# Redistributing which probability units of the first attention are transposed on VectorE and which on TensorE

A Trainium2 kernel in raw Bass, reviewed for correctness before it was run.

## The reference

~~~python
import jax, jax.numpy as jnp
from jax import lax
import numpy as np
D_MODEL = 1024
BATCH = 1
SEQ = 512
DEPTH = 1
GRID_W = 64
NA_WIDTH = D_MODEL // 2
NA_HEADS = 8
NA_HEAD_DIM = NA_WIDTH // NA_HEADS
WIN_ROWS_MAX = 8
WIN_COLS = 16
POOL_WIDTH = D_MODEL - NA_WIDTH
POOL_WINDOWS = (2, 4, 8, 16)
POOL_GROUPS = len(POOL_WINDOWS)
POOL_GROUP_DIM = POOL_WIDTH // POOL_GROUPS
MIX_WIDTH = NA_WIDTH + POOL_WIDTH
IN_WIDTH = 3 * NA_WIDTH + POOL_WIDTH
D_FF = -(-8 * D_MODEL // (3 * 256)) * 256
EPS = 1e-6
def rms_norm(x, g):
    xf = x.astype(jnp.float32)
    y = xf * lax.rsqrt(jnp.mean(xf * xf, axis=-1, keepdims=True) + EPS)
    return (y * g.astype(jnp.float32)).astype(x.dtype)
def neighbourhood_attention(q, k, v, rpb):
    B, T, H, Dh = q.shape
    rows = T // GRID_W
    wr = min(WIN_ROWS_MAX, rows)
    q = q.reshape(B, rows, GRID_W, H, Dh)
    k = k.reshape(B, rows, GRID_W, H, Dh)
    v = v.reshape(B, rows, GRID_W, H, Dh)
    row_start = jnp.clip(jnp.arange(rows) - wr // 2, 0, rows - wr)
    cols = jnp.arange(GRID_W)
    col_idx = jnp.clip(cols - WIN_COLS // 2, 0, GRID_W - WIN_COLS)[:, None] + jnp.arange(WIN_COLS)
    col_rel = col_idx - cols[:, None] + (WIN_COLS - 1)
    rpb_cols = rpb.astype(jnp.float32)[:, :, col_rel]
    scale = Dh ** -0.5
    def one_row(r):
        rs = row_start[r]
        kb = lax.dynamic_slice_in_dim(k, rs, wr, axis=1)
        vb = lax.dynamic_slice_in_dim(v, rs, wr, axis=1)
        kg = kb[:, :, col_idx]
        vg = vb[:, :, col_idx]
        qr = lax.dynamic_index_in_dim(q, r, axis=1, keepdims=False)
        row_rel = rs + jnp.arange(wr) - r + (WIN_ROWS_MAX - 1)
        bias = jnp.transpose(rpb_cols[:, row_rel], (0, 2, 1, 3))
        s = jnp.einsum('bqhd,bwqkhd->bhqwk', qr, kg,
                       preferred_element_type=jnp.float32) * scale + bias[None]
        p = jax.nn.softmax(s.reshape(B, H, GRID_W, wr * WIN_COLS), axis=-1)
        p = p.reshape(B, H, GRID_W, wr, WIN_COLS).astype(v.dtype)
        return jnp.einsum('bhqwk,bwqkhd->bqhd', p, vg)
    out = lax.map(one_row, jnp.arange(rows))
    return jnp.moveaxis(out, 0, 1).reshape(B, T, H * Dh)
def multiscale_pool(u, w_pool, pool_scale):
    B, T, C = u.shape
    uf = u.astype(jnp.float32)
    csum = jnp.concatenate([jnp.zeros((B, 1, C), jnp.float32), jnp.cumsum(uf, axis=1)], axis=1)
    t = jnp.arange(T)
    outs = []
    for g, w in enumerate(POOL_WINDOWS):
        sl = slice(g * POOL_GROUP_DIM, (g + 1) * POOL_GROUP_DIM)
        lo = jnp.clip(t - w // 2, 0, T)
        hi = jnp.clip(t + w // 2, 0, T)
        cg = csum[:, :, sl]
        mean = (cg[:, hi] - cg[:, lo]) / (hi - lo).astype(jnp.float32)[:, None]
        outs.append(mean - uf[:, :, sl])
    d = jnp.stack(outs, axis=2).astype(u.dtype)
    y = jnp.einsum('btgc,gcd->btgd', d, w_pool).reshape(B, T, C)
    return y * pool_scale
def first_inputs(seed: int = 0) -> dict:
    key = jax.random.key(seed)
    ks = jax.random.split(key, 14)
    f32 = jnp.float32
    nrm = lambda k, shape, fan_in: jax.random.normal(k, shape, f32) * fan_in ** -0.5
    gain = lambda k, shape: 1.0 + 0.02 * jax.random.normal(k, shape, f32)
    return {
        "x": jax.random.normal(ks[0], (BATCH, SEQ, D_MODEL), f32),
        "norm1_g": gain(ks[1], (DEPTH, D_MODEL)),
        "w_in": nrm(ks[2], (DEPTH, D_MODEL, IN_WIDTH), D_MODEL),
        "q_norm_g": gain(ks[3], (DEPTH, NA_HEAD_DIM)),
        "k_norm_g": gain(ks[4], (DEPTH, NA_HEAD_DIM)),
        "rpb": 0.1 * jax.random.normal(ks[5], (DEPTH, NA_HEADS, 2 * WIN_ROWS_MAX - 1, 2 * WIN_COLS - 1), f32),
        "w_pool": nrm(ks[6], (DEPTH, POOL_GROUPS, POOL_GROUP_DIM, POOL_GROUP_DIM), POOL_GROUP_DIM),
        "pool_scale": gain(ks[7], (DEPTH, POOL_WIDTH)),
        "w_out": nrm(ks[8], (DEPTH, MIX_WIDTH, D_MODEL), MIX_WIDTH),
        "norm2_g": gain(ks[9], (DEPTH, D_MODEL)),
        "w_gate": nrm(ks[10], (DEPTH, D_MODEL, D_FF), D_MODEL),
        "w_up": nrm(ks[11], (DEPTH, D_MODEL, D_FF), D_MODEL),
        "w_down": nrm(ks[12], (DEPTH, D_FF, D_MODEL), D_FF),
    }
def first_block(x, norm1_g, w_in, q_norm_g, k_norm_g, rpb, w_pool, pool_scale, w_out,
              norm2_g, w_gate, w_up, w_down):
    B, T, _ = x.shape
    for l in range(DEPTH):
        h = rms_norm(x, norm1_g[l])
        proj = h @ w_in[l]
        q = proj[..., :NA_WIDTH].reshape(B, T, NA_HEADS, NA_HEAD_DIM)
        k = proj[..., NA_WIDTH:2 * NA_WIDTH].reshape(B, T, NA_HEADS, NA_HEAD_DIM)
        v = proj[..., 2 * NA_WIDTH:3 * NA_WIDTH].reshape(B, T, NA_HEADS, NA_HEAD_DIM)
        u = proj[..., 3 * NA_WIDTH:]
        q = rms_norm(q, q_norm_g[l])
        k = rms_norm(k, k_norm_g[l])
        a = neighbourhood_attention(q, k, v, rpb[l])
        p = multiscale_pool(u, w_pool[l], pool_scale[l])
        x = x + jnp.concatenate([a, p], axis=-1) @ w_out[l]
        h2 = rms_norm(x, norm2_g[l])
        x = x + (jax.nn.silu(h2 @ w_gate[l]) * (h2 @ w_up[l])) @ w_down[l]
    return x
HEAD_DIM = 64
N_HEADS = 8
N_KV_HEADS = 2
GROUP = N_HEADS // N_KV_HEADS
WINDOW = 128
BLOCK = 128
ATTN_SCALE = HEAD_DIM ** -0.5
ATTN_WIDTH = N_HEADS * HEAD_DIM
KV_WIDTH = N_KV_HEADS * HEAD_DIM
CONV_GROUPS = 8
CONV_WIDTH = CONV_GROUPS * 64
CONV_K = 3
IN_WIDTH_2 = ATTN_WIDTH + 2 * KV_WIDTH + 3 * CONV_WIDTH + 2 * D_MODEL
D_FF_2 = 2816
FFN_CONV_K = 3
NORM_EPS = 1e-5
def rms_norm_2(x, g):
    xf = x.astype(jnp.float32)
    y = xf * lax.rsqrt(jnp.mean(xf * xf, axis=-1, keepdims=True) + NORM_EPS)
    return (y * g.astype(jnp.float32)).astype(x.dtype)
def causal_depthwise_conv(x, w):
    k_width, ch = w.shape
    return lax.conv_general_dilated(
        x, w[:, None, :].astype(x.dtype), window_strides=(1,), padding=((k_width - 1, 0),),
        dimension_numbers=("NWC", "WIO", "NWC"), feature_group_count=ch)
def sliding_window_attention(q, k, v, sinks):
    b, s, _ = q.shape
    nb = s // BLOCK
    q = q.reshape(b, nb, BLOCK, N_KV_HEADS, GROUP, HEAD_DIM)
    k = k.reshape(b, nb, BLOCK, N_KV_HEADS, HEAD_DIM)
    v = v.reshape(b, nb, BLOCK, N_KV_HEADS, HEAD_DIM)
    def with_prev(t):
        prev = jnp.pad(t, ((0, 0), (1, 0), (0, 0), (0, 0), (0, 0)))[:, :-1]
        return jnp.concatenate([prev, t], axis=2)
    kw, vw = with_prev(k), with_prev(v)
    scores = jnp.einsum("bnqhgd,bnkhd->bnhgqk", q, kw).astype(jnp.float32) * ATTN_SCALE
    qi = jnp.arange(BLOCK)[:, None]
    kj = jnp.arange(2 * BLOCK)[None, :]
    dist = qi + BLOCK - kj
    band = (dist >= 0) & (dist < WINDOW)
    real = (jnp.arange(nb)[:, None, None] > 0) | (kj[None] >= BLOCK)
    mask = band[None] & real
    scores = jnp.where(mask[None, :, None, None], scores, -jnp.inf)
    sink = jnp.broadcast_to(sinks.astype(jnp.float32).reshape(1, 1, N_KV_HEADS, GROUP, 1, 1),
                            scores.shape[:-1] + (1,))
    probs = jax.nn.softmax(jnp.concatenate([scores, sink], axis=-1), axis=-1)[..., :-1]
    out = jnp.einsum("bnhgqk,bnkhd->bnqhgd", probs.astype(v.dtype), vw)
    return out.reshape(b, s, ATTN_WIDTH)
def second_inputs(seed: int = 0) -> dict:
    key = jax.random.key(seed)
    ks = jax.random.split(key, 16)
    f32 = jnp.float32
    def nrm(k, shape, scale):
        return jax.random.normal(k, shape, f32) * scale
    return {
        "x": nrm(ks[0], (BATCH, SEQ, D_MODEL), 1.0),
        "mix_norm": 1.0 + nrm(ks[1], (DEPTH, D_MODEL), 0.02),
        "w_in": nrm(ks[2], (DEPTH, D_MODEL, IN_WIDTH_2), D_MODEL ** -0.5),
        "b_in": nrm(ks[3], (DEPTH, IN_WIDTH_2), 0.02),
        "sinks": nrm(ks[4], (DEPTH, N_HEADS), 0.5),
        "conv_w": nrm(ks[5], (DEPTH, CONV_K, CONV_WIDTH), CONV_K ** -0.5),
        "w_attn_branch": nrm(ks[6], (DEPTH, ATTN_WIDTH, D_MODEL), ATTN_WIDTH ** -0.5),
        "w_conv_branch": nrm(ks[7], (DEPTH, CONV_WIDTH, D_MODEL), CONV_WIDTH ** -0.5),
        "w_out": nrm(ks[8], (DEPTH, D_MODEL, D_MODEL), D_MODEL ** -0.5),
        "ffn_norm": 1.0 + nrm(ks[9], (DEPTH, D_MODEL), 0.02),
        "w_up": nrm(ks[10], (DEPTH, D_MODEL, 2 * D_FF_2), D_MODEL ** -0.5),
        "ffn_conv_w": nrm(ks[11], (DEPTH, FFN_CONV_K, 2 * D_FF_2), FFN_CONV_K ** -0.5),
        "w_down": nrm(ks[12], (DEPTH, D_FF_2, D_MODEL), D_FF_2 ** -0.5),
        "final_norm": 1.0 + nrm(ks[13], (D_MODEL,), 0.02),
    }
def second_block(x, mix_norm, w_in, b_in, sinks, conv_w, w_attn_branch, w_conv_branch, w_out,
              ffn_norm, w_up, ffn_conv_w, w_down, final_norm):
    h = x
    splits = np.cumsum([ATTN_WIDTH, KV_WIDTH, KV_WIDTH, CONV_WIDTH, CONV_WIDTH, CONV_WIDTH, D_MODEL])
    for l in range(DEPTH):
        xn = rms_norm_2(h, mix_norm[l])
        proj = jnp.einsum("bsd,dp->bsp", xn, w_in[l]) + b_in[l]
        q, k, v, cb, cc, cx, ga, gc = jnp.split(proj, splits, axis=-1)
        attn = sliding_window_attention(q, k, v, sinks[l])
        conv = cb * causal_depthwise_conv(cc * cx, conv_w[l])
        merged = (jax.nn.sigmoid(ga) * jnp.einsum("bsc,cd->bsd", attn, w_attn_branch[l])
                  + jax.nn.sigmoid(gc) * jnp.einsum("bsc,cd->bsd", conv, w_conv_branch[l]))
        h = h + jnp.einsum("bsd,de->bse", merged, w_out[l])
        hn = rms_norm_2(h, ffn_norm[l])
        up = causal_depthwise_conv(jnp.einsum("bsd,df->bsf", hn, w_up[l]), ffn_conv_w[l])
        gate, val = jnp.split(up, 2, axis=-1)
        h = h + jnp.einsum("bsf,fd->bsd", jax.nn.silu(gate) * val, w_down[l])
    return rms_norm_2(h, final_norm)
def setup_inputs(seed=0):
    out = dict(first_inputs(seed))
    for name, value in second_inputs(seed + 1).items():
        if name != "x":
            out[name + "_2"] = value
    return out
def reference(
    x, norm1_g, w_in, q_norm_g, k_norm_g, rpb, w_pool, pool_scale, w_out, norm2_g, w_gate, w_up,
    w_down, mix_norm_2, w_in_2, b_in_2, sinks_2, conv_w_2, w_attn_branch_2, w_conv_branch_2,
    w_out_2, ffn_norm_2, w_up_2, ffn_conv_w_2, w_down_2, final_norm_2,
):
    x = first_block(
        x, norm1_g, w_in, q_norm_g, k_norm_g, rpb, w_pool, pool_scale, w_out, norm2_g, w_gate,
        w_up, w_down,
    )
    return second_block(
        x, mix_norm_2, w_in_2, b_in_2, sinks_2, conv_w_2, w_attn_branch_2, w_conv_branch_2,
        w_out_2, ffn_norm_2, w_up_2, ffn_conv_w_2, w_down_2, final_norm_2,
    )
_drawn_inputs = setup_inputs
def setup_inputs(seed=0):
    import zlib
    import numpy as np
    out = dict(_drawn_inputs(seed))
    spreads = {}
    factors = {'norm1_g': 3.579,
     'q_norm_g': 8.0,
     'k_norm_g': 8.0,
     'rpb': 5.164,
     'pool_scale': 4.05,
     'norm2_g': 3.542,
     'mix_norm_2': 3.828,
     'b_in_2': 3.375,
     'sinks_2': 64.0,
     'ffn_norm_2': 23.24,
     'final_norm_2': 7.721}
    for name, (base, spread) in spreads.items():
        noise = np.random.default_rng([zlib.crc32(name.encode()), seed]).standard_normal(out[name].shape)
        drawn = base * np.exp(spread * noise) if base else spread * noise
        out[name] = __import__('jax').numpy.asarray(drawn.astype(out[name].dtype))
    for name, factor in factors.items():
        out[name] = (out[name] * factor).astype(out[name].dtype)
    return out
~~~

## The kernel before

This version passed the check below.

Parts that the change does not touch are left out, as marked.

~~~python
from contextlib import ExitStack
import concourse.bass as bass
from concourse import mybir
ALU = mybir.AluOpType
ACT = mybir.ActivationFunctionType
F32 = mybir.dt.float32
F32R = mybir.dt.float32r
AX_X = mybir.AxisListType.X
P = 128
MASKED = -1e30
def two_blocks(
    nc, x, norm1_g, w_in, q_norm_g, k_norm_g, rpb, w_pool, pool_scale, w_out, norm2_g, w_gate, w_up,
    w_down, mix_norm_2, w_in_2, b_in_2, sinks_2, conv_w_2, w_attn_branch_2, w_conv_branch_2,
    w_out_2, ffn_norm_2, w_up_2, ffn_conv_w_2, w_down_2, final_norm_2, out,
):
    T, D = x.shape[1], x.shape[2]
    KC = D // P
    NT = T // P
    F = w_gate.shape[2]
    FC = F // P
    assert (T, D, F, w_up_2.shape[2]) == (512, 1024, 2816, 2 * F)
    HALF = KC * P
    GROUPS = [(g, min(KC, FC - g)) for g in range(0, FC, KC)]
    HEADS, HD = 8, 64
    GRID = 64
    ROWS = T // GRID
    RB, CB = rpb.shape[2], rpb.shape[3]
    UNITS = 16
    QUARTERS = 4
    QC = KC // QUARTERS
# ... lines 31 to 33 left out
    FFN_PANELS = FC + len(GROUPS) * D // 256
# ... lines 35 to 38 left out
    PANELS = FFN2 + FFN_PANELS
    with ExitStack() as ctx:
        def sb(name, shape, dt=F32):
            return ctx.enter_context(nc.sbuf_tensor(name, shape, dt))
        def sem(name):
            return ctx.enter_context(nc.semaphore(name))
        ps = ctx.enter_context(nc.psum_tensor("ps", [P, 8, 512], F32))
# ... lines 46 to 55 left out
        sq_sum = sb("sq_sum", [P, T])
        sq = sb("sq", [P, 2, T])
        ident = sb("ident", [P, P])
        ones = sb("ones", [P, P])
# ... lines 60 to 84 left out
        V_ROWS = [0, 0, 0]
# ... lines 86 to 96 left out
        Q_ROW = V_ROWS[0]
        V_ROWS[0] += 2
        taps = ffn_conv_w_2[0].rearrange("t (r c) -> t r c", c=P)
        FR = 2 * FC
# ... lines 101 to 103 left out
        NV = sum(V_ROWS)
# ... lines 105 to 111 left out
        bias = mid[:, 6144:10240]
        p1 = mid[:, 10240:11264].rearrange("p (b s) -> p b s", b=2)
        pt1 = mid[:, 11264:12288].rearrange("p (b s) -> p b s", b=2)
        PAD = 8
        U = T + 2 * PAD
# ... lines 117 to 120 left out
        BR = 256
        BIAS_ROWS = [(c, 0, (ROWS - 1) * CB + 24) if c < 8 else (c, 8, (ROWS - 1) * CB + 23) for c in range(16)]
# ... lines 123 to 136 left out
        CZ = T + 4
# ... lines 138 to 199 left out
        inv_ready = sem("inv_ready")
        probs_ready = sem("probs_ready")
        probs_turned = sem("probs_turned")
        pt_ready = sem("pt_ready")
        pv_done = sem("pv_done")
        heads_hi = sem("heads_hi")
        heads_ready = sem("heads_ready")
# ... lines 207 to 243 left out
        WARM_FIRST, WARM_NEXT = 6, 4
        def first_cols(q, m):
            return slice(m * HALF + q * QC * P, m * HALF + (q + 1) * QC * P)
        def low_of(t):
            return t.bitcast(F32)
        def bank(n, m):
            return ps[:, (2 * (n % 2) if n >= 0 else 6) + m, :]
        def static(n):
            return isinstance(n, int)
        def ffn_plan(base):
            plan, n = [], base
            for f0, nf in GROUPS:
                plan.append((n, n + nf, f0, nf))
                n += nf + D // 256
            return plan
        def squares_before(r):
            return NT + KC * (r - 1) if r else 0
        SPAN = UNITS + 3
        def beside(first, count, units):
            steps = [(n, m, k) for n in range(first, first + count) for m in range(2)
                     for k in range(0, KC, 2)]
            cut = [len(steps) * u // units for u in range(units + 1)]
            return [steps[a:b] for a, b in zip(cut, cut[1:])] + [[] for _ in range(SPAN - units)]
        IN1_ORDER = (0, 2, 4, 1, 3, 5, 6, 7)
        QK = [("qk"[c % 2], c // 2) for c in range(8)]
        HALF_QK = len(QK) // 2
        def qk_panel(c):
            return (0, 1, 3, 4)[2 * (c // 4) + c % 2]
        def qk_block(c):
            return c // 2 % 2
        def qk_chunk(c):
            name, i = QK[c]
            return (q1 if name == "q" else k1)[:, i, :]
        def qk_bank(c):
            return ps[:, 4 + c if c < HALF_QK else 4 + c % 2, :]
        steps1 = [s for steps in beside(IN1 + 3, 5, 1) for s in steps][KC // 2:]
        BESIDE1 = []
        for count in (4, 4, 4, 3, 3, 3, 3, 2, 2, 2, 2, 2, 2, 0, 0, 0, 0, 0, 0):
            BESIDE1.append(steps1[:count])
            steps1 = steps1[count:]
        assert not steps1
        def v_bank(a):
            return ps[:, 6 + a, :] if a < 2 else bank(5, a - 2)
        Q_TAKE_AT, K_TAKE_AT, SUMS_QK_AT, ROOTS_AT, INVERT_AT = 1, 3, 4, 5, 5
        SPREAD_AT, NORM_AT = {6: (4, 5), 8: (6, 7)}, {7: (4, 5), 9: (6, 7)}
        V_TURN_AT, V_TAKE_AT = {0: (0, 1), 7: (2, 3)}, 6
        V_COPY_AT = {1: (0, 1), 8: (2, 3)}
        SUMS_AT = {8: (0, (0,)), 9: (1, (0, 1)), 11: (2, (0,)), 12: (2, (1, 2)),
                   13: (3, (0,)), 14: (3, (1, 2)), 15: (3, (3,))}
        MEANS_AT, POOL_AT = {9: 0, 10: 1, 13: 2, 16: 3}, {10: 0, 11: 1, 14: 2, 17: 3}
        OUT1_AT = {13: 0, 14: 4, 15: 1, 16: 5, 17: 2, 18: 6}
        AFTER = 2
        BESIDE2 = beside(IN2 + 4, 5, SPAN) + [[] for _ in range(AFTER)]
        IN2_ORDER = (0, 1, 2, 3, 5, 7, 6, 8, 4)
        CONV_PART = {IN2 + 3: (0, 0), IN2 + 4: (1, 0), IN2 + 5: (2, 0),
                     IN2 + 6: (1, 1), IN2 + 7: (2, 1), IN2 + 8: (0, 1)}
        def ends(part):
            return [u for u, steps in enumerate(BESIDE2) for n, m, k in steps
                    if CONV_PART[n][0] == part and k == KC - 2]
        CX_END, CB_END = ends(2), [0, 0] + ends(0)
        CONV_AT = [(x + 1, x + 2, max(x + 3, y + 1), max(x + 3, y + 1) + 1) for x, y in zip(CX_END, CB_END)]
        def probs(p, u):
            return p[:, u % 4, :] if u % 4 < 2 else sq[:, u % 4 - 2, :]
        DVE_TURNS = (2, 4)
        def by_pe(u):
            return u - u % 2 not in DVE_TURNS
        def pe_turns(u):
            return sum(by_pe(v) for v in range(u))
        def unit1(u):
            return 2 * (u // 4) + u % 2, ((3, 0), (1, 2))[u // 2 % 2]
        def keys1(b):
            return (b - 1, b) if b else (0, 3)
        def unit2(u):
            return 2 * (u // 4) + u % 2, ((0, 1), (2, 3))[u // 2 % 2]
        assert (PANELS - 1) % 2 == 0
        LAST = PANELS - D // 256
        def y_bank(t, half):
            return ps[:, 4 * (1 - half) + t, :]
        def y_half(half):
            return slice(512 * half, 512 * half + 512)
        Y_PARTS = ((0, slice(0, 512)), (1, slice(0, 256)), (1, slice(256, 512)))
        def inner(ap):
            return ap.rearrange("p (w x) -> p w x", x=GRID)[:, :, 8:56].rearrange("p w (b c) -> p b w c", c=16)
        def border(ap):
            return ap.rearrange("p (w e c) -> p w e c", e=8, c=8)[:, :, 0:8:7, :]
        def rows_up(ap, dim):
            dims = [list(d) for d in ap.ap]
            offset = ap.offset + (ROWS - 1) * dims[dim][0]
            dims[dim][0] = -dims[dim][0]
            return bass.AP(ap.tensor, offset, dims)
        def inner_q(ap):
            return rows_up(ap[:, P:T].rearrange("p (b c w) -> p b w c", b=3, c=16), 2)
        def border_q(ap):
            return rows_up(ap[:, 0:P].rearrange("p (e c w) -> p w e c", e=2, c=8), 1)
        def by_chunk(ap):
            return ap.rearrange("p (w j c) -> p j w c", j=4, c=16)
        def twice(ap):
            return bass.AP(ap.tensor, ap.offset, [list(ap.ap[0]), [0, 2], list(ap.ap[-1])])
        block = ctx.enter_context(nc.Block())
        @block.sync
        def _(sp):
            def load_x(q):
                c = slice(q * QC * P, (q + 1) * QC * P)
                sp.dma_start(x_in[:, :, c], x[0, :, c].rearrange("(t p) c -> p t c", p=P)).then_inc(x_landed[q], 16)
            def load(n, s, srcs, chunks=KC):
                for m, src in enumerate(srcs):
                    if not static(n) or n >= 2:
                        sp.wait_ge(w_lo_ready, 2 * n + m - 3)
                    sp.dma_start(
                        w_stage[:, s, m * HALF:(m + 1) * HALF].rearrange("p (k c) -> p k c", c=P)[:, 0:chunks, :],
                        src.rearrange("(k p) c -> p k c", p=P)).then_inc(w_landed[s][m], 16)
            def cols(w, c):
                return w[:, bass.ds(c, P)]
            def load_pairs(n0, panels, w, c0):
                with sp.Fori(0, panels // 2) as i:
                    for j in range(2):
                        c = c0 + i * 512 + j * 256
                        load(n0 + 2 * i + j, (n0 + j) % 2, [cols(w, c), cols(w, c + P)],
                             w.shape[0] // P)
            def load_ffn(base, w_g, w_u, up0, w_d):
                for n0, nd, f0, nf in ffn_plan(base):
                    with sp.Fori(0, nf // 2) as i:
                        for j in range(2):
                            c = i * 256 + (f0 + j) * P
                            load(n0 + 2 * i + j, (n0 + j) % 2, [cols(w_g, c), cols(w_u, c + up0)])
                    load_pairs(nd, D // 256, w_d[f0 * P:(f0 + nf) * P, :], 0)
            def load_first(q, signals):
                for m in range(2):
# ... lines 372 to 423 left out
        def _(pool):
# ... lines 425 to 459 left out
            low_part(2, 0)
            pool.wait_ge(bias_landed, 16 * len(BIAS_ROWS))
            pool.wait_ge(sq_added, NT)
            for h in range(HEADS // 2):
# ... lines 464 to 490 left out
        def _(act):
# ... lines 492 to 496 left out
            def high_part(n, s, m, read=None):
                act.wait_ge(w_landed[s][m], 8 * n - 8 * s + 16)
                if read is not None:
                    act.wait_ge(mm_done, 2 * read + m + 1)
                elif not static(n) or n >= 2:
                    act.wait_ge(mm_done, 2 * n + m - 3)
                c = slice(m * HALF, (m + 1) * HALF)
                act.activation(w_hi[:, s, c], w_stage[:, s, c], ACT.Copy).then_inc(w_hi_ready, 1)
            def ahead(n, s, blocks=(0, 1)):
                if not static(n) or n + 2 < PANELS:
                    for m in blocks:
                        high_part(n + 2, s, m)
            def norm_chunk(r, m, par, gain):
                act.activation(chunk(h_hi, m), chunk(xT, m), ACT.Copy, scale=col(gain, m)).then_inc(x_scaled, 1)
                if r or m >= 2:
                    wait_apart(sq_added, squares_before(r) + m - 1)
                act.activation(sq[:, par, :], chunk(xT, m), ACT.Square).then_inc(x_squared, 1)
            def norm_root(r):
                act.wait_ge(norm_summed, r + 1)
# ... lines 516 to 565 left out
            def exps(u, p):
                act.wait_ge(scores_read, u + 1)
                for i in range(2):
                    q = probs(p, u)[:, i * 256:(i + 1) * 256]
                    act.activation(q, q, ACT.Exp, scale=-1.0, bias=neg_max[:, u % 2, i:i + 1],
                                   accum_out=exp_sum[:, u % 2, i:i + 1]).then_inc(exp_done, 1)
            def copy_pt(u, pt):
                act.wait_ge(probs_turned, pe_turns(u + 1))
                if u >= 2:
                    act.wait_ge(pv_done, u - 1)
                act.activation(pt[:, u % 2, :], ps[:, 6, :], ACT.Copy).then_inc(pt_ready, 1)
            for u in range(SPAN):
                if u == UNITS - 1:
                    copy_pt(u - 2, pt1)
                if u < UNITS:
                    exps(u, p1)
                if u == Q_TAKE_AT:
                    for c in (4, 6):
# ... lines 584 to 589 left out
                if 2 <= u < UNITS + 2 and u != UNITS - 1 and by_pe(u - 2):
                    copy_pt(u - 2, pt1)
                if u == ROOTS_AT + 1:
                    root_high(1)
                if u >= 6 and u % 4 == 2:
                    a = (u - 6) // 4
                    act.wait_ge(pv_done, 4 * a + 4)
                    act.activation(inner(chunk(g_hi, a)), inner_q(ps[:, 7, :]), ACT.Copy)
                    act.activation(border(chunk(g_hi, a)), border_q(ps[:, 7, :]), ACT.Copy).then_inc(heads_hi, 1)
# ... lines 599 to 617 left out
            def ffn(base, r, second):
                done = FC if second else 0
                for gi, (n0, nd, f0, nf) in enumerate(ffn_plan(base)):
                    if gi == 0:
                        norm_root(r)
                    with act.Fori(0, nf // 2) as i:
                        for j in range(2):
# ... lines 625 to 640 left out
                            act.activation(chunk(g_hi, 2 * i + j), up, ACT.Copy).then_inc(f_hi, 1)
                    if gi < len(GROUPS) - 1:
                        with act.Fori(0, 2) as i:
                            for j in range(2):
                                ahead(nd + 2 * i + j, (nd + j) % 2)
                    elif not second:
                        update_norm(nd, 2, "mix")
            update_norm(OUT1, 1, "norm2")
# ... lines 649 to 659 left out
            for u in range(SPAN + AFTER):
# ... lines 661 to 667 left out
                if u >= 6 and u % 4 == 2:
                    a = (u - 6) // 4
                    act.wait_ge(pv_done, UNITS + 4 * a + 4)
                    act.activation(chunk(g_hi, a), ps[:, 7, :], ACT.Copy).then_inc(heads_hi, 1)
                for c, at in enumerate(CONV_AT):
# ... lines 673 to 685 left out
            def gate_pair(m, behind=2, n=None):
                for e in range(2):
                    if n is not None:
                        ahead(n, (MIX2 + 1) % 2, [e])
                    wait_apart(evacuated, 2 * MIX2 + 4 * m + behind + 1 + e)
# ... lines 691 to 739 left out
        def _(dve):
# ... lines 741 to 743 left out
            def add_squares(r, m, squares):
                dve.wait_ge(x_squared, squares_before(r) + m + 1)
                if not static(m) or m:
                    dve.wait_ge(sq_added, squares_before(r) + m)
                dve.wait_ge(sum_cleared, r)
# ... lines 749 to 754 left out
            def norm_low(r, m, par, gain):
                x_low(r, m, gain)
                add_squares(r, m, sq[:, par, :])
            def norm_factor(r):
                dve.wait_ge(norm_rooted, r + 1)
# ... lines 760 to 782 left out
            def x_take(m):
                dve.wait_ge(x_turned, m + 1)
                dve.tensor_copy(chunk(xT, m), ps[:, m % 4, :]).then_inc(x_ready, 1)
            def x_low_of_bank(m):
                dve.wait_ge(x_scaled, m + 1)
                dve.scalar_tensor_tensor(chunk(h_lo, m), ps[:, m % 4, :], col("norm1", m),
                                         low_of(chunk(h_hi, m)), ALU.mult, ALU.subtract)\
                   .then_inc(h_ready, 1)
            for q in range(QUARTERS):
                for m in range(QC * q, QC * q + QC):
                    x_take(m)
                for m in range(QC * q, QC * q + QC):
                    x_low_of_bank(m)
            for t in range(NT):
                dve.wait_ge(x_squared, t + 1)
                dve.tensor_scalar(sq_sum[:, t * P:(t + 1) * P], ident[:, :], x_sq[:, t:t + 1], None,
                                  ALU.mult).then_inc(sq_added, 1)
            norm_factor(0)
            def q_take(c):
                n, m = qk_panel(c), qk_block(c)
                dve.wait_ge(mm_done, 2 * n + m + 1)
                b = bank(n or -1, m)
                dve.tensor_tensor(inner_q(qk_chunk(c)), inner(b), inner(rs[:, :]), ALU.mult)
                dve.tensor_tensor(border_q(qk_chunk(c)), border(b), border(rs[:, :]),
                                  ALU.mult).then_inc(evacuated, 1)
            def k_take(c):
                take_in(qk_panel(c), qk_block(c), qk_panel(c), qk_chunk(c))
            def qk_invert(half):
                dve.wait_ge(qk_rooted, half + 1)
                dve.reciprocal(qk_root[:, :], qk_root[:, :]).then_inc(qk_inverted, 1)
            def root_low(half):
                dve.wait_ge(qk_high, half + 1)
                dve.tensor_tensor(qk_parts[1], qk_root[:, :], low_of(qk_parts[0]), ALU.subtract).then_inc(qk_low, 1)
            def qk_norm(c):
                dve.wait_ge(qk_spread, c + 1)
                dve.scalar_tensor_tensor(qk_chunk(c), qk_chunk(c), col(QK[c][0]), qk_bank(c),
                                         ALU.mult, ALU.mult).then_inc(qk_ready, 1)
            def v_take(n, m):
                if n == 5:
                    dve.wait_ge(v_turned, m + 1)
                dve.wait_ge(mm_done, 2 * n + m + 1)
                dve.tensor_tensor(v_t[:, m, 0:T].rearrange("p (j w c) -> p j w c", j=4, c=16),
                                  by_chunk(bank(n, m)), by_chunk(rs[:, :]), ALU.mult).then_inc(evacuated, 1)
            def v_copy(a):
                dve.wait_ge(v_turned, a + 1)
                dve.tensor_copy(v1[:, :, a * P:(a + 1) * P],
                                v_bank(a).rearrange("p (j c) -> p j c", j=4)).then_inc(v_ready, 1)
            def normalise(u, p):
                i = u % 2
                dve.wait_ge(exp_done, 2 * u + 2)
                total = exp_sum[:, i, :]
                if u >= UNITS:
                    dve.wait_ge(sink_done, u - UNITS + 1)
                    dve.tensor_tensor(exp_all[:, i, :], total, exp_sink[:, i, :], ALU.add).then_inc(sum_ready, 1)
                    dve.wait_ge(sum_ready, u - UNITS + 1)
                    total = exp_all[:, i, :]
                dve.reciprocal(inv_sum[:, i, :], total).then_inc(inv_ready, 1)
                dve.wait_ge(inv_ready, u + 1)
                for b in range(2):
                    q = probs(p, u)[:, b * 256:(b + 1) * 256]
                    ins = dve.tensor_scalar(q, q, inv_sum[:, i, b:b + 1], None, ALU.mult)
                ins.then_inc(probs_ready, 1)
            def turn_pair(u, p, pt):
                dve.wait_ge(probs_ready, u + 2)
                dve.wait_ge(pv_done, u)
                both = p[:, 0:2, :] if u % 4 == 0 else sq[:, :, :]
                for i in range(4):
                    for j in range(4):
                        rows, cols = (t.rearrange("p b (n c) -> p (b n) c", c=P) for t in
                                      (both[32 * i:32 * i + 32, :, :], pt[32 * j:32 * j + 32, :, :]))
                        ins = dve.transpose(cols[:, :, 32 * i:32 * i + 32], rows[:, :, 32 * j:32 * j + 32])
                ins.then_inc(pt_ready, 2)
            def negated_scores(u, p, tables, factor, bound):
                for i, table in enumerate(tables):
                    c = slice(i * 256, (i + 1) * 256)
                    ins = dve.tensor_tensor_reduce(
                        out=probs(p, u)[:, c], in0=ps[:, 4 + u % 2, c], in1=table, scale=-factor,
                        scalar=bound, op0=ALU.add, op1=ALU.min, accum_out=neg_max[:, u % 2, i:i + 1])
                ins.then_inc(scores_read, 1)
            for c in (0, 2):
                q_take(c)
            for c in (1, 3):
                k_take(c)
            v_take(2, 0)
            dve.wait_ge(vec_turned, 1)
            dve.tensor_copy(vec[:, KC:NV], ps[:, 5, KC:NV]).then_inc(vec_ready, 1)
            dve.wait_ge(vec_ready, 1)
            qk_invert(0)
            root_low(0)
            v_take(2, 1)
            for c in range(HALF_QK):
                qk_norm(c)
            dve.wait_ge(bias_ready, HEADS)
            def pool_sums(g, doublings):
                m = g % 2
                body = u_pad[:, m, PAD:PAD + T]
                if 0 in doublings:
                    n = IN1 + 6 + g // 2
                    if g >= 2:
                        dve.wait_ge(pool_mm, g - 1)
                    take_in(n, m, n, body)
                    dve.wait_ge(evacuated, 2 * n + m + 1)
                for k in doublings:
                    d = 1 << k
                    src, n_in = (win[:, (k - 1) % 2, :], U - d + 1) if k else (u_pad[:, m, :], U)
                    if k:
                        dve.wait_ge(win_step, steps_before(g) + k)
                    dve.tensor_tensor(win[:, k % 2, 0:n_in - d], src[:, 0:n_in - d], src[:, d:n_in],
                                      ALU.add).then_inc(win_step, 1)
            def pool_means(g):
                m = g % 2
                body = u_pad[:, m, PAD:PAD + T]
                w = 1 << g
                sums = win[:, m, PAD - w:PAD - w + T]
                def ends(ap):
                    return ap.rearrange("p (b x) -> p b x", x=8)[:, 0:64:63, :]
                dve.wait_ge(win_step, steps_before(g) + g + 1)
                dve.tensor_tensor(edge[:, m, :, :], ends(sums), inv_edge[:, g, :, :], ALU.mult).then_inc(win_step, 1)
                dve.wait_ge(win_step, steps_before(g) + g + 2)
                dve.tensor_tensor(ends(body), edge[:, m, :, :], ends(body), ALU.subtract).then_inc(win_step, 1)
                mid_part = slice(8, T - 8)
                dve.scalar_tensor_tensor(body[:, mid_part], sums[:, mid_part], 0.5 / w, body[:, mid_part],
                                         ALU.mult, ALU.subtract).then_inc(pool_in, 1)
            def steps_before(g):
                return sum(3 + i for i in range(g))
            for u in range(SPAN + 1):
                if u < UNITS:
                    h, bs = unit1(u)
                    dve.wait_ge(scores_done, u + 1)
                    if u >= 4:
                        dve.wait_ge(probs_turned, pe_turns(u - 3))
                    at = [bias[:, (2 * h + s) * 256:(2 * h + s + 1) * 256] for s in range(2)]
                    negated_scores(u, p1, [at[b == 0] for b in bs], 1.0, -4 * MASKED)
                for a in V_COPY_AT.get(u, ()):
                    v_copy(a)
                if u == min(SUMS_AT):
                    dve.memset(u_pad[:, :, 0:PAD], 0.0)
                    dve.memset(u_pad[:, :, PAD + T:U], 0.0).then_inc(pads_cleared, 1)
                    dve.wait_ge(pads_cleared, 1)
                    dve.wait_ge(edge_ready, 1)
                if u >= 7 and u % 4 == 3:
                    a = (u - 7) // 4
                    dve.wait_ge(heads_hi, a + 1)
                    dve.tensor_tensor(inner(chunk(g_lo, a)), inner_q(ps[:, 7, :]),
                                      inner(low_of(chunk(g_hi, a))), ALU.subtract)
                    dve.tensor_tensor(border(chunk(g_lo, a)), border_q(ps[:, 7, :]),
                                      border(low_of(chunk(g_hi, a))), ALU.subtract).then_inc(heads_ready, 1)
                if 1 <= u <= UNITS:
                    normalise(u - 1, p1)
                if u - 2 in DVE_TURNS:
                    turn_pair(u - 2, p1, pt1)
                if u == INVERT_AT:
                    qk_invert(1)
                for c in NORM_AT.get(u, ()):
                    qk_norm(c)
                if u == Q_TAKE_AT:
                    for c in (4, 6):
                        q_take(c)
                if u == K_TAKE_AT:
                    for c in (5, 7):
                        k_take(c)
                if u == V_TAKE_AT:
                    dve.memset(sq_sum[:, :], 0.0).then_inc(sum_cleared, 1)
                    for m in range(2):
                        v_take(5, m)
                    root_low(1)
                if u in MEANS_AT:
                    pool_means(MEANS_AT[u])
                if u in SUMS_AT:
                    pool_sums(*SUMS_AT[u])
                if u - 1 in POOL_AT:
                    g = POOL_AT[u - 1]
                    dve.wait_ge(pool_hi, g + 1)
                    dve.scalar_tensor_tensor(chunk(g_lo, 4 + g), ps[:, g, :], col("pool", g),
                                             low_of(chunk(g_hi, 4 + g)), ALU.mult, ALU.subtract)\
                       .then_inc(pool_ready, 1)
            dve.tensor_scalar(neg_sink[:, :], sink[:, :], -1.0, None, ALU.mult).then_inc(sink_ready, 1)
            dve.wait_ge(sink_ready, 1)
            def update(n, e, par, m):
                dve.wait_ge(mm_done, 2 * n + e + 1)
                dve.tensor_tensor(chunk(xT, m), chunk(xT, m), bank(par, e), ALU.add).then_inc(evacuated, 1)
            def update_norm(n0, r, gain):
                with dve.Fori(0, 2) as i:
                    for j in range(2):
                        n = n0 + 2 * i + j
                        for e in range(2):
                            update(n, e, n0 + j, 4 * i + 2 * j + e)
                        for e in range(2):
                            dve.wait_ge(evacuated, 2 * n + e + 1)
                            norm_low(r, 4 * i + 2 * j + e, e, gain)
                dve.wait_ge(sum_high, r)
                dve.tensor_tensor(sum_parts[1], sq_sum[:, :], low_of(sum_parts[0]), ALU.subtract).then_inc(sum_low, 1)
            def ffn(base, r, second):
                done = FC if second else 0
                norm_factor(r)
                for gi, (n0, nd, f0, nf) in enumerate(ffn_plan(base)):
                    with dve.Fori(0, nf // 2) as i:
                        for j in range(2):
                            n = n0 + 2 * i + j
                            f = done + f0 + j + 2 * i
                            off = 2 if second else 0
                            for e in range(2):
                                take_in(n, e, n0 + j, f_in[:, 2 * e + j, off:off + T])
                            if second:
                                c = f0 + j + 2 * i
                                for tap in range(2):
                                    for e in range(2):
                                        o = f_cv[:, 2 * e + j, :]
                                        if tap:
                                            dve.wait_ge(f_tap_vec, 4 * (f - FC) + e + 1)
                                        else:
                                            dve.wait_ge(evacuated, 2 * n + e + 1)
                                            dve.wait_ge(f_tap_act, 2 * (f - FC) + e + 1)
                                        dve.scalar_tensor_tensor(
                                            o, f_in[:, 2 * e + j, 1 - tap:1 - tap + T],
                                            col(f"fconv{1 - tap}", c + FC * e), o, ALU.mult, ALU.add)\
                                           .then_inc(f_tap_vec, 1)
                                dve.wait_ge(f_tap_vec, 4 * (f - FC) + 4)
                            else:
                                dve.wait_ge(evacuated, 2 * n + 2)
                            t = f_cv if second else f_in
                            gate, up = t[:, j, 0:T], t[:, 2 + j, 0:T]
                            dve.wait_ge(f_silu, f + 1)
                            dve.tensor_tensor(up, gate, up, ALU.mult).then_inc(f_prod, 1)
                            dve.wait_ge(f_hi, f + 1)
                            dve.tensor_tensor(chunk(g_lo, 2 * i + j), up, low_of(chunk(g_hi, 2 * i + j)),
                                              ALU.subtract).then_inc(f_ready, 1)
                    if gi < len(GROUPS) - 1:
                        with dve.Fori(0, 2) as i:
                            for j in range(2):
                                for e in range(2):
                                    update(nd + 2 * i + j, e, nd + j, 4 * i + 2 * j + e)
                    elif not second:
                        update_norm(nd, 2, "mix")
            update_norm(OUT1, 1, "norm2")
# ... lines 1018 to 1138 left out
        def _(pe):
# ... lines 1140 to 1149 left out
            def open_block(n, m):
                pe.wait_ge(w_lo_ready, 2 * n + m + 1)
                if not static(n) or n >= 2:
                    pe.wait_ge(evacuated, 2 * n + m - 3)
            def of(hi, lo):
                return lambda m, k: (hi[:, k * T:(k + 1) * T], lo[:, k * T:(k + 1) * T])
            H, G = of(h_hi, h_lo), of(g_hi, g_lo)
            def panel(n, par, operands, ready=None, base=0, order=range(KC)):
                order = list(order)
                for blocks in ([(0, 1)] if ready is not None else [(0,), (1,)]):
                    for m in blocks:
                        open_block(n, m)
                    for a, k in enumerate(order):
                        if ready is not None:
                            pe.wait_ge(ready, base + k + 1)
                        step(par % 2, blocks, k, operands, a == 0, a == len(order) - 1)
            def busy(count):
                for _ in range(count):
# ... lines 1168 to 1255 left out
            block(2, 0)
            pe.wait_ge(vec_landed, 16 * (len(vec_loads) + 4))
            at = 0
            for tile, rows in enumerate(V_ROWS):
# ... lines 1260 to 1267 left out
            def turn_probs(u, p):
                if not by_pe(u):
                    return
                pe.wait_ge(probs_ready, u + 1)
                if u:
                    pe.wait_ge(pt_ready, u)
                for j in range(4):
                    ins = pe.transpose(ps[:, 6, j * P:(j + 1) * P], probs(p, u)[:, j * P:(j + 1) * P], ident[:, :])
                ins.then_inc(probs_turned, 1)
            def score_pair(u, unit, queries, keys):
                for i in range(2):
                    for e in range(2):
# ... lines 1280 to 1284 left out
                        if i == 1:
                            ins.then_inc(scores_done, 1)
            def value_pair(u, unit, pt, value, keys):
                pe.wait_ge(pt_ready, u + 2)
                if u % 4 == 0 and u:
                    pe.wait_ge(heads_ready, u // 4)
                bs = unit(u % UNITS)[1]
                for i, b in enumerate(bs):
                    seen = [(s, j) for s, j in enumerate(keys(b)) if j >= 0]
                    for s, j in seen:
                        for e in range(2):
                            h = unit((u + e) % UNITS)[0]
                            ins = pe.matmul(ps[HD * e:HD * e + HD, 7, b * P:(b + 1) * P], value(h, j),
                                            pt[:, e, (2 * i + s) * P:(2 * i + s + 1) * P],
                                            start=(s, j) == seen[0], stop=(s, j) == seen[-1])
                            if (i, s) == (1, seen[-1][0]):
                                ins.then_inc(pv_done, 1)
            def beside_unit(steps):
                for n, m, k in steps:
# ... lines 1304 to 1332 left out
            for u in range(0, SPAN + 1, 2):
# ... lines 1334 to 1343 left out
                if u >= 4:
                    pe.wait_ge(v_ready, 2 if u - 4 < UNITS // 2 else 4)
                    value_pair(u - 4, unit1, pt1, lambda h, j: v1[:, j, h * HD:(h + 1) * HD], keys1)
                if 4 <= u < UNITS + 2:
                    turn_probs(u - 2, p1)
                beside_unit(BESIDE1[u] if u < SPAN else [])
                for a in V_TURN_AT.get(u, ()):
# ... lines 1351 to 1355 left out
                if u == 2:
                    pe.wait_ge(v_ready, 2)
                    turn_probs(0, p1)
                pool_matmul(u)
                if 4 <= u < UNITS + 2:
                    turn_probs(u - 1, p1)
                if u in SPREAD_AT:
                    pe.wait_ge(scores_read, u + 2)
# ... lines 1364 to 1369 left out
                if u == 2:
                    turn_probs(1, p1)
                if u + 1 < SPAN:
                    pool_matmul(u + 1)
# ... lines 1374 to 1458 left out
            NF = GROUPS[-1][1]
            F_DONE = FC + GROUPS[-1][0]
# ... lines 1461 to 1479 left out
_INS = ["x", "norm1_g", "w_in", "q_norm_g", "k_norm_g", "rpb", "w_pool", "pool_scale", "w_out", "norm2_g",
# ... lines 1481 to 1483 left out
def kernel(**inputs):
# ... lines 1485 to 1489 left out
    for name in _INS:
        a = np.ascontiguousarray(inputs[name])
        arrays["in_" + name] = a
        args.append(nc.dram_tensor("in_" + name, a.shape, mybir.dt.from_np(a.dtype), kind="ExternalInput").ap())
    shape = inputs["x"].shape
    args.append(nc.dram_tensor("out_0", shape, F32, kind="ExternalOutput").ap())
# ... lines 1496 to 1499 left out
~~~

## The change

The first attention transposes each unit's probabilities either on TensorE, through PSUM bank 6 with a ScalarE copy, or directly on VectorE with 32x32 blocks. The change gives VectorE unit 1 in its step 3 and units 2 and 3 in its step 5, and returns units 4 and 5 to TensorE. The helper now takes one unit, or an even unit and the next one, so a single unit can be turned as well. The aim is to put VectorE's transposes where it has slack and shorten the path to the first value matmuls.

~~~diff
--- before.py
+++ after.py
@@ -303,11 +303,11 @@
         CX_END, CB_END = ends(2), [0, 0] + ends(0)
         CONV_AT = [(x + 1, x + 2, max(x + 3, y + 1), max(x + 3, y + 1) + 1) for x, y in zip(CX_END, CB_END)]
         def probs(p, u):
             return p[:, u % 4, :] if u % 4 < 2 else sq[:, u % 4 - 2, :]
-        DVE_TURNS = (2, 4)
+        DVE_TURNS = {3: (1,), 5: (2, 3)}
         def by_pe(u):
-            return u - u % 2 not in DVE_TURNS
+            return all(u not in units for units in DVE_TURNS.values())
         def pe_turns(u):
             return sum(by_pe(v) for v in range(u))
         def unit1(u):
             return 2 * (u // 4) + u % 2, ((3, 0), (1, 2))[u // 2 % 2]
@@ -841,18 +841,20 @@
                 for b in range(2):
                     q = probs(p, u)[:, b * 256:(b + 1) * 256]
                     ins = dve.tensor_scalar(q, q, inv_sum[:, i, b:b + 1], None, ALU.mult)
                 ins.then_inc(probs_ready, 1)
-            def turn_pair(u, p, pt):
-                dve.wait_ge(probs_ready, u + 2)
-                dve.wait_ge(pv_done, u)
-                both = p[:, 0:2, :] if u % 4 == 0 else sq[:, :, :]
+            def turn_units(units, p, pt):
+                u, n = units[0], len(units)
+                dve.wait_ge(probs_ready, u + n)
+                if u >= 2:
+                    dve.wait_ge(pv_done, u)
+                source = p[:, u % 2:u % 2 + n, :] if u % 4 < 2 else sq[:, u % 2:u % 2 + n, :]
                 for i in range(4):
                     for j in range(4):
                         rows, cols = (t.rearrange("p b (n c) -> p (b n) c", c=P) for t in
-                                      (both[32 * i:32 * i + 32, :, :], pt[32 * j:32 * j + 32, :, :]))
+                                      (source[32 * i:32 * i + 32, :, :], pt[32 * j:32 * j + 32, u % 2:u % 2 + n, :]))
                         ins = dve.transpose(cols[:, :, 32 * i:32 * i + 32], rows[:, :, 32 * j:32 * j + 32])
-                ins.then_inc(pt_ready, 2)
+                ins.then_inc(pt_ready, n)
             def negated_scores(u, p, tables, factor, bound):
                 for i, table in enumerate(tables):
                     c = slice(i * 256, (i + 1) * 256)
                     ins = dve.tensor_tensor_reduce(
@@ -928,10 +930,10 @@
                     dve.tensor_tensor(border(chunk(g_lo, a)), border_q(ps[:, 7, :]),
                                       border(low_of(chunk(g_hi, a))), ALU.subtract).then_inc(heads_ready, 1)
                 if 1 <= u <= UNITS:
                     normalise(u - 1, p1)
-                if u - 2 in DVE_TURNS:
-                    turn_pair(u - 2, p1, pt1)
+                if u == 5:
+                    turn_units(DVE_TURNS[u], p1, pt1)
                 if u == INVERT_AT:
                     qk_invert(1)
                 for c in NORM_AT.get(u, ()):
                     qk_norm(c)
@@ -940,8 +942,10 @@
                         q_take(c)
                 if u == K_TAKE_AT:
                     for c in (5, 7):
                         k_take(c)
+                if u == 3:
+                    turn_units(DVE_TURNS[u], p1, pt1)
                 if u == V_TAKE_AT:
                     dve.memset(sq_sum[:, :], 0.0).then_inc(sum_cleared, 1)
                     for m in range(2):
                         v_take(5, m)
~~~

## The check

The check is the build for the chip, then a run in the instruction-level simulator with its race detector on. The run must end, and the outputs must be finite and agree with the reference within bounds. The ways it can end:

A. it passes
B. a data race: two accesses to the same memory (SBUF, PSUM or DRAM) that nothing orders, a PSUM bank conflict among them
C. a semaphore race: a wait that different increments can meet, or an increment or clear that is not ordered with a wait and can change what the wait sees
D. deadlock or hang: instructions wait on each other for ever, whether the build finds the cycle, the simulator stops, or the run times out
E. NaN or inf turns up in an output or on the way
F. wrong values: finite, but they differ from the reference by more than the check allows
G. a read of memory that was never written or still holds another tile's data, or an access out of bounds
H. the build refuses the kernel: no space, an operand or instruction that the hardware rules do not allow, or a check of the builder such as low-precision accumulation
I. the chip stops the program with an error

## The review, before the run

**`pt_ready`, two producers (least trusted).** Unit 0 is still counted by ScalarE in `copy_pt(0)`. Unit 1 is now counted by VectorE at u=3, and nothing orders these two increments. A wait for 1 would be ambiguous, but the only such wait was in `turn_probs(1)`, which now returns early because `by_pe(1)` is false.

The first remaining wait is `value_pair(0)` with `pe.wait_ge(pt_ready, u + 2)`, that is 2. The next increment is +2 for units 2 and 3, behind `dve.wait_ge(pv_done, u)` with u=2. That needs `value_pair(0)` finished, so value 2 can only mean both first increments.

From there the counts are 4 after VectorE's pair and 5 and 6 from `copy_pt(4)` and `copy_pt(5)`. The total is 1+1+2+12 = 16, as before, so waits in the second attention keep their meaning.

**`probs_turned`.** Only TensorE increments it, for units 0 and 4 to 15. `copy_pt(4)` waits for `pe_turns(5)` = 2, and `copy_pt(5)` waits for 3. The guard before slot reuse follows the same function: u=5 waits for 1, u=8 for 2, u=9 for 3. For units ≥ 16 `by_pe` is true as before.

**`pt1` slots.**
- Unit 1 is the first writer of slot 1, so skipping the `pv_done` wait is right; waiting there would be circular.
- Units 2 and 3 overwrite both slots after `pv_done` ≥ 2, when both matmul streams of `value_pair(0)` have ended.
- `copy_pt(4)` waits for `pv_done` ≥ 3 and `copy_pt(5)` for ≥ 4, which cover the reads of units 2 and 3.

**Probability slots.** Unit 1 is in `p1[:, 1, :]`, selected by `p[:, u % 2:u % 2 + n, :]`. Units 2 and 3 are `sq[:, 0:2, :]`. Their next writers are `negated_scores(5)` and `negated_scores(6)`, later on the same in-order VectorE queue. The source waits, `probs_ready` ≥ 2 and ≥ 4, are met by the `normalise` calls already issued at u=2 and u=4.

**Shapes.** For one unit the rearrange gives [32, 4, 32] operands instead of [32, 8, 32]. The strides 512 and 128 still merge. Source block (i, j) goes to destination block (j, i), as before. The increment is `n` on the last of 16 transposes, and both routes leave the same layout.

**Deadlock.**
- VectorE u=5 needs `pv_done` ≥ 2 from TensorE u=4. That needs `scores_read` ≥ 4 and `pt_ready` ≥ 2, both from VectorE u≤3 and ScalarE u=2.
- TensorE u=6 does `value_pair(2)` (`pt_ready` 4), then `turn_probs(4)` (`probs_ready` 5, VectorE u=5). It then does `turn_probs(5)` (`probs_ready` 6, and `pt_ready` 5 from ScalarE u=6).
- ScalarE's `copy_pt(4)` needs only `turn_probs(4)` and `pv_done` ≥ 3, so `root_high(1)` still follows. VectorE's `root_low(1)` at u=6 is reached, and u=7 then supplies `scores_read` 8 for the spread.
- ScalarE u=7 needs `turn_probs(5)`, which precedes the spread and the next panel steps. No cycle appears.

**PSUM bank 6.** Units 4 and 5 bring TensorE writes to bank 6 at u=6, two steps of u earlier than before. Unit 0's copy out is covered by `pt_ready` ≥ 4, and `v_copy(0)` by `v_ready` ≥ 2. `v_bank(2)` and `v_bank(3)` are banks 2 and 3, and the spread uses banks 4 and 5.

The second query/key sum is in omitted code. If it sat in bank 6, ScalarE's root read at u=5 would have to be ordered before `turn_probs(4)`, and VectorE's turn does not give that order, because it precedes `qk_invert(1)`. From u=2 on, the visible layout of the first attention keeps bank 6 for turned probabilities and borrows score banks for the second spread, so this seems unlikely.

**Numerics and initialisation.** Transposes only move data, and every block of each `pt1` slot is written before it is read.

Chances: A 79%, B 8%, C 6%, D 3%, E 0.5%, F 1.5%, G 0.5%, H 1%, I 0.5%.

Forecast: A

## The result

The version failed with a data race.

~~~text
RaceCondition: Single-core race (core 0)
WRITE(sq) without proper synchronization with prior op READ(sq) which is DVE instruction #125, but this WRITE is only synchronized with DVE instructions through #122.
Prior Instruction I-3280 : DVE StreamTranspose wait:S[pv_done]>=2 out=[dt.float32@mid_set+11264:[[14400, 32], [128, 8], [1, 32]]] in=[dt.float32@sq_set:[[1024, 32], [128, 8], [1, 32]]] 
Current Instruction I-3300 : DVE TENSOR_TENSOR_REDUCE_ADD_MIN wait:S[probs_turned]>=1 out=[dt.float32@sq_set:[[1024, 128], [1, 256]], dt.float32@neg_max_set:[[4, 128], [1, 1]]] in=[dt.float32@ps_set+2048:[[4096, 128], [1, 256]], dt.float32@mid_set+7168:[[14400, 128], [1, 256]], 4000000000000000000000000000000, -1] isa_opcode=174 verify=True op_name=TENSOR_TENSOR_REDUCE_ADD_MIN rd1_en=True subdim=0 shape=CustomDveShape.TTSS imm2=0.0 row=1 perf_max=0 stateful=False 
~~~

## The repair

A later version passed the same check. Against the failing version:

~~~diff
--- before.py
+++ after.py
@@ -907,18 +907,20 @@
                                          ALU.mult, ALU.subtract).then_inc(pool_in, 1)
             def steps_before(g):
                 return sum(3 + i for i in range(g))
             for u in range(SPAN + 1):
                 if u < UNITS:
                     h, bs = unit1(u)
                     dve.wait_ge(scores_done, u + 1)
                     if u >= 4:
                         dve.wait_ge(probs_turned, pe_turns(u - 3))
+                        if not by_pe(u - 4):
+                            dve.wait_ge(pt_ready, u - 3)
                     at = [bias[:, (2 * h + s) * 256:(2 * h + s + 1) * 256] for s in range(2)]
                     negated_scores(u, p1, [at[b == 0] for b in bs], 1.0, -4 * MASKED)
                 for a in V_COPY_AT.get(u, ()):
                     v_copy(a)
                 if u == min(SUMS_AT):
                     dve.memset(u_pad[:, :, 0:PAD], 0.0)
                     dve.memset(u_pad[:, :, PAD + T:U], 0.0).then_inc(pads_cleared, 1)
                     dve.wait_ge(pads_cleared, 1)
                     dve.wait_ge(edge_ready, 1)
~~~

## Why

**The fault.** The reported write is `negated_scores(6)`.
- Its output is `sq` at offset 0, which is `probs(p, 6)` because 6 % 4 = 2.
- Its scores come from `ps` + 2048, which is bank 4, so u is even.
- Its table starts at `mid` + 7168, which is `bias` + 1024. That is head 2, and `unit1(6)` is (2, (1, 2)).
- Its wait for `probs_turned` ≥ 1 is `pe_turns(3)`: only unit 0 of units 0, 1 and 2 goes through TensorE.

The prior read is the first of the 16 transposes in `turn_units((2, 3), ...)`. It reads `sq` at partition 0, writes `mid` + 11264 (the start of `pt1`) and carries the wait `pv_done` ≥ 2. The new code issues it at u=5.

So unit 6 overwrites unit 2's slot one step after VectorE's transposes read it. The only guard for that reuse is `dve.wait_ge(probs_turned, pe_turns(u - 3))`. It counts TensorE's turns, so it says nothing about a unit that VectorE turns itself. The other wait, `scores_done` ≥ 7, did not carry the order either, by the tool's account.

**The number 122.** In VectorE's u=5 step, `normalise(4)` issues a reciprocal and then two `tensor_scalar` instructions, and the transposes follow. If the first transpose is #125, the scalings are #123 and #124 and the reciprocal is #122. VectorE waits for that reciprocal with `dve.wait_ge(inv_ready, u + 1)`. That reciprocal is the latest of its own instructions that VectorE has waited for (the later wait for `probs_ready` ≥ 4 is for older work), which fits "only synchronized with DVE instructions through #122". Between the transposes and the write only `qk_invert(1)` is issued, and it waits for `qk_rooted`, not for the transposes.

**Why the version before passed.** It turned units 2 and 3 at u=4. At u=5, `normalise(4)` issued a later reciprocal and waited for it, which covered the transposes before the write at u=6. Moving the turn to u=5, after `normalise(4)`, put it behind the last such wait. In step u=6 `negated_scores` comes before `normalise(5)`.

Only that reuse lost its order:
- Unit 1 is turned at u=3 and overwritten at u=5, with the `inv_ready` wait of u=4 between.
- Unit 3's slot is overwritten at u=7, with the wait of u=6 between.

**The repair.** `if not by_pe(u - 4): dve.wait_ge(pt_ready, u - 3)` adds a wait at u=5, 6 and 7, for 2, 3 and 4. The one at u=6 removes the reported race.

Before the pair's increment `pt_ready` can reach only 2, from `copy_pt(0)` and unit 1. The next ScalarE increment, `copy_pt(4)`, needs `pv_done` ≥ 3. That comes from `value_pair(2)`, which itself waits for `pt_ready` ≥ 4. So only `ins.then_inc(pt_ready, n)` on the last of the 16 transposes can satisfy the wait for 3.

This is a real ordering of the write behind the reads, not a silenced check. The waits at u=5 and u=7 cover reuses that the `inv_ready` waits already ordered. They make the guard follow the transposing engine for all three units that VectorE turns. No other line changed, and the repaired version passed.

**Not settled.** The order inside TensorE's u=6 step before the value matmuls is in lines left out. That `scores_done` carries no newer VectorE progress is inferred from the message.

## On a chip

Harm is unlikely, though nothing shown measures this write-after-read on VectorE. The Trainium skill's VectorE page models an instruction as held until all earlier Vector instructions finish when its SBUF input starts in another quadrant than the last one read; the last transpose reads from quadrant 3, and the score reduction reads its table in SBUF from partition 0, and only the reciprocal lies between, so by that model one of the two would be held. The page also says its DRAIN does not make a same-engine read-after-write safe, so queue order alone is no general guarantee.

## The review in hindsight

The step that went wrong is "Their next writers are `negated_scores(5)` and `negated_scores(6)`, later on the same in-order VectorE queue." It took issue order as completion order, and closed the reuse of the probability slots without naming a wait. It also left out `negated_scores(7)`, which overwrites unit 3's slot.

The visible code argued against that assumption. `normalise` waits on VectorE for its own `inv_ready` before it uses the reciprocal, and the `update_norm` loop waits for its own `evacuated`.

The review had worked out the guard's numbers for u=5, 8 and 9 and skipped u=6. There the guard is again `probs_turned` ≥ 1, met by unit 0 alone, so it cannot cover unit 2. Listing VectorE's instructions from `turn_units` at u=5 to `negated_scores(6)` would have shown no wait for the transposes.

The least trust was placed on `pt_ready`, whose counts were sound. The 8% given to a data race came with a worry about bank 6, not `sq`.

## What to carry to other kernels

When work moves from one engine to another, check every guard that protects the source buffer's reuse: a guard that counts only the first engine's completions no longer covers the moved units. An overwrite later on the same engine still needs a wait or an explicit drain that covers the earlier read, so name it for each reuse. When an operation moves to a later step, look for waits on later instructions that used to order it by accident and now lie in front of it.
